# A change to a kernel

A Trainium2 kernel in Tile for eight cores. Each change is traced through the code before it is run; then its result is given, and at the end why.

## The inputs

From the reference program:

~~~python
D_MODEL = 2048
BATCH = 1
SEQ = 1024
DEPTH = 1
CHUNK = 64
Q_BLOCK = 128
N_MIXERS = 4
BRANCH = D_MODEL
EPS = 1e-6
NEG_INF = -1e30
DIFF_V_DIM = 256
DIFF_HEADS = BRANCH // DIFF_V_DIM
DIFF_QK_DIM = DIFF_V_DIM // 2
BAND_HEAD_DIM = 64
BAND_HEADS = BRANCH // BAND_HEAD_DIM
BAND_PAST_CHUNKS = 8
BAND_PAST = BAND_PAST_CHUNKS * CHUNK
BAND_LEN = BAND_PAST + CHUNK
REL_CLIP = 256
FOX_HEAD_DIM = 128
FOX_HEADS = BRANCH // FOX_HEAD_DIM
POOL_WINDOWS = (2, 4, 8, 16)
POOL_GROUP = BRANCH // len(POOL_WINDOWS)
kernel_name = "hybrid_interleaved_streaming_encoder"
_drawn_inputs = setup_float32
def setup_float32(seed: int = 0) -> dict:
    key = jax.random.key(0)
    ks = jax.random.split(key, 24)
    f32 = jnp.float32
    def nrm(k, shape, scale):
        return jax.random.normal(k, shape, f32) * scale
    D, W = D_MODEL, BRANCH
    return {
        "x": nrm(ks[0], (BATCH, SEQ, D), 1.0),
        "c": nrm(ks[1], (BATCH, D), 1.0),
        "ada_w": nrm(ks[2], (DEPTH, D, 3 * D), 0.5 * D ** -0.5),
        "ada_b": nrm(ks[3], (DEPTH, 3 * D), 0.02),
        "norm_pre": 1.0 + nrm(ks[4], (DEPTH, D), 0.05),
        "norm_post": 1.0 + nrm(ks[5], (DEPTH, D), 0.05),
        "diff_w_in": nrm(ks[6], (D, 4 * W), D ** -0.5),
        "diff_w_out": nrm(ks[7], (W, D), W ** -0.5),
        "diff_lambda_q1": nrm(ks[8], (DIFF_QK_DIM,), 0.1),
        "diff_lambda_k1": nrm(ks[9], (DIFF_QK_DIM,), 0.1),
        "diff_lambda_q2": nrm(ks[10], (DIFF_QK_DIM,), 0.1),
        "diff_lambda_k2": nrm(ks[11], (DIFF_QK_DIM,), 0.1),
        "diff_subln": 1.0 + nrm(ks[12], (DIFF_V_DIM,), 0.05),
        "band_w_in": nrm(ks[13], (D, 4 * W), D ** -0.5),
        "band_w_out": nrm(ks[14], (W, D), W ** -0.5),
        "band_rel_bias": nrm(ks[15], (BAND_HEADS, 2 * REL_CLIP + 1), 0.5),
        "fox_w_in": nrm(ks[16], (D, 4 * W + FOX_HEADS), D ** -0.5),
        "fox_w_out": nrm(ks[17], (W, D), W ** -0.5),
        "fox_forget_bias": 2.0 + nrm(ks[18], (FOX_HEADS,), 0.5),
        "pool_w_in": nrm(ks[19], (D, 2 * W), D ** -0.5),
        "pool_w_out": nrm(ks[20], (W, D), W ** -0.5),
        "pool_group_w": nrm(ks[21], (len(POOL_WINDOWS), POOL_GROUP, POOL_GROUP), POOL_GROUP ** -0.5),
        "pool_scale": 1.0 + nrm(ks[22], (W,), 0.1),
    }
def setup_float32(seed=0):
    import zlib
    import numpy as np
    out = dict(_drawn_inputs(seed))
    spreads = {}
    factors = {'norm_pre': 3.249,
     'norm_post': 3.669,
     'diff_lambda_q1': 6.293,
     'diff_lambda_k1': 8.0,
     'diff_lambda_q2': 6.444,
     'diff_lambda_k2': 5.28,
     'diff_subln': 4.149}
    for name, (base, spread) in spreads.items():
        noise = np.random.default_rng([zlib.crc32(name.encode()), seed]).standard_normal(out[name].shape)
        drawn = base * np.exp(spread * noise) if base else spread * noise
        out[name] = __import__('jax').numpy.asarray(drawn.astype(out[name].dtype))
    for name, factor in factors.items():
        out[name] = (out[name] * factor).astype(out[name].dtype)
    return out
def setup_inputs():
    return {k: jnp.asarray(v).astype(jnp.bfloat16) for k, v in setup_float32(0).items()}
~~~

## The kernel

This version passes the check below.

~~~python
from contextlib import ExitStack
import concourse.bass as bass
from concourse import mybir
from concourse.libnrt import PhysicalAddress, get_dma_mask_from_physical, logical_to_physical_core_id
ALL = [list(range(8))]
ACT = mybir.ActivationFunctionType
ALU = mybir.AluOpType
AX = mybir.AxisListType
BF = mybir.dt.bfloat16
F32 = mybir.dt.float32
D = 2048
S = 1024
KT = 16
EPS = 1e-6
LAMBDA_INIT = 0.8 - 0.6
QK_SCALE = 128 ** -0.5
def input_shard_spec():
    eight = ("core_a", "core_b", "hbm")
    return {"c": (None, eight), "ada_w": (None, eight, None)}
def kernel(tc, ins, outs):
    nc = tc.nc
    out = outs[0]
    x = ins["x"][0]
    ada_w = ins["ada_w"][0]
    ada_b = ins["ada_b"]
    w_in = ins["diff_w_in"]
    w_out = ins["diff_w_out"]
    with ExitStack() as ctx:
        const = ctx.enter_context(tc.sbuf_pool(name="const", bufs=1))
        big = ctx.enter_context(tc.sbuf_pool(name="big", bufs=1))
        wk = ctx.enter_context(tc.sbuf_pool(name="wk", bufs=2))
        st = ctx.enter_context(tc.sbuf_pool(name="st", bufs=4))
        early_ctx = ExitStack()
        early = early_ctx.enter_context(tc.sbuf_pool(name="early", bufs=1))
        ps_acc = ctx.enter_context(tc.psum_pool(name="ps_acc", bufs=2))
        ps_s = ctx.enter_context(tc.psum_pool(name="ps_s", bufs=2))
        ps_o = ctx.enter_context(tc.psum_pool(name="ps_o", bufs=2))
        def acc(shape, dt, name):
            return ps_acc.tile(shape, dt, name=name, tag="acc")
        def spb(shape, dt, name):
            return ps_s.tile(shape, dt, name=name, tag="sp")
        def ob(shape, dt, name):
            return ps_o.tile(shape, dt, name=name, tag="o")
        qkT = big.tile([128, 4, S], BF, name="qkT")
        v_sb = big.tile([128, 8, 256], BF, name="v_sb")
        zg = big.tile([128, 8, 256], BF, name="zg")
        gs = const.tile([128, 256], BF, name="gs")
        hT = big.tile([128, 64, 16, KT], BF, name="hT")
        orecv = [big.tile([128, 8, 2, 2, 16], BF, name=f"orecv{b}") for b in range(4)]
        xr = early.tile([128, 2, 8, 2, 8, 16], BF, name="xr")
        hA = early.tile([128, KT, 256], BF, name="hA")
        mall = const.tile([128, 9, 32], F32, name="mall")
        gall = const.tile([68, 512], BF, name="gall")
        w_sb = big.tile([128, KT, 4, 256], BF, name="w_sb", tag="w_sb")
        ww = w_in.rearrange("(kt p) n -> p kt n", p=128)
        aw = ada_w.rearrange("(kt p) n -> p kt n", p=128)
        xres = big.tile([128, 4, 512], BF, name="xres")
        rows = early.tile([1, 512], BF, name="rows")
        adag = early.tile([128, 2, D], BF, name="adag")
        def h_tile(t, k):
            return hA[:, k, t * 128:(t + 1) * 128] if t < 2 else hT[:, t * 8:(t + 1) * 8, :, k]
        def evac_v(t, p):
            nc.vector.tensor_copy(v_sb[:, t, :], p)
        def evac_z(t, p):
            tz = wk.tile([128, 256], F32, name="tz")
            nc.scalar.activation(tz[:], p, ACT.Tanh, scale=0.5)
            nc.vector.scalar_tensor_tensor(zg[:, t, :], tz[:], 1.0, p, ALU.add, ALU.mult)
        def sub_gain(t):
            nc.gpsimd.tensor_tensor(zg[:, t, :], zg[:, t, :], gs[:], ALU.mult)
        def proj(t, ga, gb, bank=acc):
            p = bank([128, (gb - ga) * 256], F32, "pvz")
            for k in range(KT):
                nc.tensor.matmul(p[:], lhsT=h_tile(t, k), rhs=w_sb[:, k, ga:gb, :],
                                 start=(k == 0), stop=(k == KT - 1))
            return p
        def load_w(g, k0, k1):
            nc.sync.dma_start(out=w_sb[:, k0:k1, g, :], in_=ww[:, k0:k1, bass.ds(c0 + g * D, 256)])
        def after(dst, src):
            nc.vector.tensor_copy(dst, src)
        start = ExitStack()
        start.enter_context(tc.manual_schedule())
        ident = const.tile([128, 128], BF, name="ident")
        nc.gpsimd.memset(ident[:], 0.0)
        nc.gpsimd.affine_select(
            out=ident[:], in_=ident[:], pattern=[[-1, 128]], compare_op=ALU.not_equal,
            fill=1.0, base=0, channel_multiplier=1)
        eps = const.tile([128, 1], F32, name="eps")
        nc.vector.memset(eps[:], EPS)
        half = const.tile([128, 1], F32, name="half")
        nc.vector.memset(half[:], -0.5)
        ones = const.tile([1, 128], BF, name="ones")
        nc.vector.memset(ones[:], 1.0)
        onesf = const.tile([1, 128], F32, name="onesf")
        nc.vector.memset(onesf[:], 1.0)
        quad = const.tile([128, 4, 32], F32, name="quad")
        nc.vector.tensor_reduce(quad[:, 0, :], ident[:].rearrange("p (b i) -> p i b", i=32), axis=AX.X, op=ALU.add)
        nc.vector.tensor_copy(quad[:, 1:4, :], quad[:, 0:1, :].to_broadcast([128, 3, 32]))
        quadb = const.tile([128, 4, 32], BF, name="quadb")
        nc.vector.tensor_copy(quadb[:], quad[:])
        mcol = const.tile([128, 1], F32, name="mcol")
        nc.vector.tensor_reduce(mcol[:], ident[:].rearrange("p (s j) -> p s j", j=16)[:, :, 0:8], axis=AX.XY, op=ALU.add)
        nc.vector.tensor_scalar(mcol[:], mcol[:], -1e30, None, ALU.mult)
        selg = const.tile([68, 4, 1], F32, name="selg")
        nc.vector.tensor_reduce(selg[:, :, 0], ident[0:68, 0:68].rearrange("p (m g) -> p g m", g=4), axis=AX.X,
                                op=ALU.add)
        sel = const.tile([68, 4, 32], BF, name="sel")
        nc.vector.tensor_copy(sel[:], selg[:].to_broadcast([68, 4, 32]))
        cs = const.tile([2, 128], BF, name="cs")
        cg = const.tile([48, 128], BF, name="cg")
        ada = early.tile([128, 2, 2 * D], BF, name="ada")
        xown = early.tile([128, D], BF, name="xown")
        nc.gpsimd.dma_start(out=cs[:], in_=ins["c"][0].rearrange("(a b) -> a b", b=128))
        pid_act = nc.scalar.partition_id()
        nc.scalar.dma_start(out=xown[:].unsqueeze(1),
                            in_=x.rearrange("(p r) c -> p r c", r=8)[:, bass.ds(pid_act, 1), :])
        nc.scalar.dma_start(out=cg[0:16, :], in_=ins["norm_pre"][0].rearrange("(a b) -> a b", b=128))
        nc.scalar.dma_start(out=cg[16:48, :], in_=ada_b[0, 0:2 * D].rearrange("(a b) -> a b", b=128))
        ends = [6, 9, 13, 17, 21, 25, 29, 32]
        for a, z in zip([0] + ends, ends):
            nc.sync.dma_start(out=ada[:, :, a * 128:z * 128], in_=aw[:, :, a * 128:z * 128])
            if a == 0:
                pid = nc.sync.partition_id()
                c0 = nc.sync.snap(pid * 256)
        load_w(2, 0, 2)
        cc1 = ExitStack()
        cc = cc1.enter_context(tc.collective(
            replica_groups=ALL,
            shared_outs=[xr[:], hT[:], mall[:, 0:8, :], gall[0:64, :]] + [o[:] for o in orecv[0:3]], sems=12))
        sem_mod, sem_gate, sem_gate2, sem_h01, sem_h47 = cc.sems[0:5]
        sem_h = cc.sems[5:7]
        sem_x = cc.sems[7:9]
        sem_o = list(cc.sems[9:12])
        csp = ob([128, 2], BF, "csp")
        nc.tensor.transpose(csp[:], cs[:], ident[0:2, 0:2])
        th = const.tile([128, 2], F32, name="th")
        nc.scalar.activation(th[:], csp[:], ACT.Tanh, scale=0.5)
        cact = const.tile([128, 2], BF, name="cact")
        nc.vector.tensor_scalar(th[:], th[:], 0.5, 0.5, ALU.mult, ALU.add)
        nc.vector.tensor_tensor(cact[:], th[:], csp[:], ALU.mult)
        mp = acc([128, 32], F32, "mp")
        def mod_cols(n0, n1):
            for n in range(n0, n1):
                for k in range(2):
                    nc.tensor.matmul(mp[:, n:n + 1], lhsT=ada[:, k, n * 128:(n + 1) * 128], rhs=cact[:, k:k + 1],
                                     start=(k == 0), stop=(k == 1))
        mod_cols(0, 9)
        cgp = ob([128, 48], BF, "cgp")
        nc.tensor.transpose(cgp[:], cg[:], ident[0:48, 0:48])
        mod_cols(9, 13)
        ss = st.tile([128, 1], F32, name="ss")
        sq = st.tile([128, 2], F32, name="sq")
        xh = xown[:].rearrange("p (a b) -> p a b", a=2)
        xn = early.tile([128, 2, 1024], BF, name="xn")
        xl = early.tile([128, 2, 1024], BF, name="xl")
        nc.scalar.activation(xl[:, 0, :], xh[:, 0, :], ACT.Square, scale=D ** -0.5, accum_out=sq[:, 0:1])
        nc.vector.scalar_tensor_tensor(xl[:, 1, :], xh[:, 1, :], 1.0 / D, xh[:, 1, :], ALU.mult, ALU.mult,
                                       accum_out=sq[:, 1:2])
        nc.vector.scalar_tensor_tensor(ss[:], sq[:, 0:1], EPS, sq[:, 1:2], ALU.add, ALU.add)
        npre = const.tile([128, KT], F32, name="npre")
        nc.vector.tensor_copy(npre[:], cgp[:, 0:16])
        nc.vector.tensor_copy(mall[:, 8, 0:16], cgp[:, 16:32])
        nc.vector.tensor_scalar(mall[:, 8, 16:32], cgp[:, 32:48], 1.0, None, ALU.add)
        rs = st.tile([128, 1], F32, name="rs")
        nc.gpsimd.tensor_tensor(rs[:], ss[:], half[:], ALU.pow)
        for q in range(2):
            nc.vector.tensor_scalar(xn[:, q, :], xh[:, q, :], rs[:], None, ALU.mult)
        tx = ob([128, KT, 32], BF, "tx")
        for k in range(KT):
            nc.tensor.transpose(tx[:, k, :], xn[0:32, k // 8, (k % 8) * 128:(k % 8) * 128 + 128], ident[0:32, 0:32])
            if k == 7:
                mod_cols(13, 17)
        mod_cols(17, 21)
        xs = early.tile([128, 2, 2, 8, 16], BF, name="xs")
        def gather_x(q):
            nc.vector.tensor_copy(xs[:, q], tx[:, q * 8:(q + 1) * 8, :].rearrange("p k (t j) -> p t k j", t=2))
        def send_x(q):
            m = cc.remote_dma_broadcast_einops(
                xr[:, q].rearrange("p r t k j -> p r (t k j)"), xs[:, q].rearrange("p t k j -> p (t k j)"),
                remote_sem=sem_x[q], repeat="R p c -> S p R c")
            cc.wait_inc(sem_x[q], m, acquire=[xr[:, q]])
        def low(q, e):
            c = slice(e * 512, (e + 1) * 512)
            nc.vector.scalar_tensor_tensor(xl[:, q, c], xh[:, q, c], rs[:], xn[:, q, c], ALU.mult, ALU.subtract)
        low(0, 0)
        gather_x(0)
        send_x(0)
        xp = [spb([128, 8, 128], F32, "tp") for q in range(2)]
        mpart = const.tile([128, 32], F32, name="mpart")
        def full(q, ka, kb):
            for kk in range(ka, kb):
                for i, part in enumerate((xn, xl)):
                    nc.tensor.matmul(xp[q][:, kk, :], lhsT=part[:, q, kk * 128:(kk + 1) * 128], rhs=ident[:],
                                     start=(i == 0), stop=(i == 1))
        full(0, 0, 4)
        mod_cols(21, 25)
        low(0, 1)
        low(1, 0)
        mod_cols(25, 29)
        mod_cols(29, 32)
        after(w_sb[0:1, 2:10:2, 2, 0:1], xl[0:1, 0, 512:516])
        load_w(2, 2, 4)
        load_w(2, 4, 8)
        load_w(2, 8, 12)
        nc.vector.tensor_copy(mpart[:], mp[:])
        low(1, 1)
        full(0, 4, 8)
        n = cc.remote_dma_broadcast_einops(mall[:, 0:8, :], mpart[:], remote_sem=sem_mod, repeat="R p c -> S p R c")
        cc.wait_inc(sem_mod, n, acquire=[mall[:, 0:8, :]])
        gather_x(1)
        full(1, 0, 8)
        mod = const.tile([128, 32], F32, name="mod")
        nc.vector.tensor_reduce(mod[:], mall[:].rearrange("p r m -> p m r"), axis=AX.X, op=ALU.add)
        after(w_sb[0:1, 12:16:2, 2, 0:1], mod[0:1, 0:2])
        for k in range(12, KT, 2):
            load_w(2, k, k + 2)
        bcol = mod[:, 0:16]
        acol = const.tile([128, KT], F32, name="acol")
        nc.vector.tensor_tensor(acol[:], mod[:, 16:32], npre[:], ALU.mult)
        def modulate(t, engines):
            for k, e in engines:
                dst = hA[:, k, t * 128:(t + 1) * 128].rearrange("p (r j) -> p r j", j=16)
                src = xr[:, k // 8, :, t, k % 8, :]
                if e == "A":
                    nc.scalar.activation(dst, src, ACT.Identity, scale=acol[:, k:k + 1], bias=bcol[:, k:k + 1])
                else:
                    eng = nc.vector if e == "D" else nc.gpsimd
                    eng.tensor_scalar(dst, src, acol[:, k:k + 1], bcol[:, k:k + 1], ALU.mult, ALU.add)
        def send_h(ta, tb, ho, sem):
            m = cc.remote_dma_broadcast_einops(
                hT[:, ta * 8:tb * 8].rearrange("p (t r) j k -> p t r (j k)", r=8),
                ho[:].rearrange("p t j k -> p t (j k)"),
                remote_sem=sem, repeat="R p t c -> S p t R c")
            cc.wait_inc(sem, m, acquire=[hT[:, ta * 8:tb * 8]])
        def cols(c, n):
            return c.unsqueeze(1).to_broadcast([128, n, c.shape[1]])
        def own_h(ta, tb, name):
            n = (tb - ta) * 16
            ho = early.tile([128, tb - ta, 16, KT], BF, name=name)
            hm = early.tile([128, 32, KT], F32, name=name + "m", tag="hm")
            for q in range(2):
                nc.vector.tensor_tensor(
                    hm[:, 0:n, q * 8:(q + 1) * 8],
                    xp[q][:, :, ta * 16:tb * 16].rearrange("p k j -> p j k"),
                    cols(acol[:, q * 8:(q + 1) * 8], n), ALU.mult)
            nc.vector.tensor_tensor(ho[:].rearrange("p t j k -> p (t j) k"), hm[:, 0:n], cols(bcol, n), ALU.add)
            return ho
        h47 = early.tile([128, 4, 16, KT], BF, name="h47")
        def own_h47(k0, k1):
            for k in range(k0, k1):
                src = xp[k // 8][:, k % 8, 64:128].rearrange("p (t j) -> p t j", j=16)
                nc.scalar.activation(h47[:, :, :, k], src, ACT.Identity, scale=acol[:, k:k + 1], bias=bcol[:, k:k + 1])
        def pair(c):
            p = [acc([128, 256], F32, "pvz") for t in range(2)]
            def part(t, ka, kb):
                for k in range(ka, kb):
                    nc.tensor.matmul(p[t][:], lhsT=h_tile(t, k), rhs=w_sb[:, k, c:c + 1, :],
                                     start=(k == 0), stop=(k == KT - 1))
            return p, part
        def mod_units(e, *units):
            for t, k in units:
                modulate(t, [(k, e)])
        mod_units("D", (0, 0), (0, 2), (1, 0), (1, 2), (1, 3))
        mod_units("A", (0, 1), (1, 1), (0, 4), (0, 6), (1, 4), (1, 6))
        mod_units("P", (0, 3))
        send_x(1)
        mod_units("P", (0, 5), (0, 7), (1, 5))
        h2 = own_h(2, 3, "h2")
        send_h(2, 3, h2, sem_h[0])
        mod_units("P", (1, 7))
        h3 = own_h(3, 4, "h3")
        send_h(3, 4, h3, sem_h[1])
        after(w_sb[0:1, 0:16:8, 3, 0:1], h3[0:1, 0, 0, 0:2])
        load_w(3, 0, 8)
        load_w(3, 8, KT)
        after(w_sb[0:1, 0, 1, 0:1], h3[0:1, 0, 0, 0:1])
        load_w(1, 0, KT)
        mod_units("D", (0, 11), (1, 9), (1, 8), (1, 11), (0, 13), (0, 15), (1, 13), (1, 15))
        mod_units("A", (0, 8), (0, 10), (1, 10), (0, 12), (1, 12))
        mod_units("P", (0, 9), (0, 14), (1, 14))
        v01, part = pair(2)
        part(0, 0, 4)
        part(1, 0, 4)
        part(0, 4, 8)
        part(1, 4, 8)
        part(0, 8, 12)
        part(1, 8, 12)
        part(0, 12, 16)
        part(1, 12, 16)
        evac_v(0, v01[0][:])
        evac_v(1, v01[1][:])
        own_h47(0, 4)
        h01 = own_h(0, 2, "h01")
        send_h(0, 2, h01, sem_h01)
        after(w_sb[0:1, 0, 0, 0:1], h01[0:1, 0, 0, 0:1])
        load_w(0, 0, KT)
        own_h47(4, KT)
        send_h(4, 8, h47, sem_h47)
        evac_v(2, proj(2, 2, 3, ob)[:])
        evac_v(3, proj(3, 2, 3)[:])
        for i, nme in enumerate(("q1", "k1", "q2", "k2")):
            nc.sync.dma_start(out=rows[:, i * 128:(i + 1) * 128], in_=ins["diff_lambda_" + nme][:].unsqueeze(0))
        nc.sync.dma_start(out=gs[:], in_=ins["diff_subln"][:].unsqueeze(0).to_broadcast([128, 256]))
        gpost = const.tile([128, 512], BF, name="gpost")
        nc.sync.dma_start(out=gpost[:], in_=ins["norm_post"][0].rearrange("(g c) -> g c", g=4).unsqueeze(1)
                          .to_broadcast([4, 32, 512]))
        nc.sync.dma_start(out=adag[:], in_=aw[:, :, 2 * D:])
        nc.sync.dma_start(out=gall[64:68, :], in_=ada_b[0, 2 * D:].rearrange("(a b) -> a b", b=512))
        for g in range(4):
            for b in range(4):
                nc.sync.dma_start(
                    out=xres[g * 32:(g + 1) * 32, b, :].unsqueeze(1),
                    in_=x.rearrange("(b p r) c -> b p r c", b=4, r=8)[b, :, bass.ds(pid, 1), g * 512:(g + 1) * 512])
        z01, part = pair(3)
        part(0, 0, 8)
        part(1, 0, 8)
        part(0, 8, 16)
        evac_z(0, z01[0][:])
        part(1, 8, 16)
        evac_z(1, z01[1][:])
        for t in range(2, 4):
            evac_z(t, proj(t, 3, 4)[:])
        def qk_steps(b):
            for m in ((2, 3, 0, 1) if b == 0 else (0, 2, 1, 3)):
                p = acc([128, 512], F32, "pqk")
                g, mm = divmod(m, 2)
                for k in range(KT):
                    nc.tensor.matmul(p[:], lhsT=w_sb[:, k, g, mm * 128:(mm + 1) * 128],
                                     rhs=hT[:, b * 32:(b + 1) * 32, :, k],
                                     start=(k == 0), stop=(k == KT - 1))
                    if k == KT - 1:
                        nc.scalar.activation(qkT[:, m, b * 512:(b + 1) * 512], p[:], ACT.Copy,
                                             scale=QK_SCALE if g == 0 else 1.0)
                    yield
        def scores(i):
            nk = (i + 1) * 128
            sums = st.tile([128, 2], F32, name="sums")
            mx = st.tile([128, 2], F32, name="mx")
            if i < 4:
                sp = spb([128, 1024], F32, "sp")
                maps = [sp[:, 0:nk], sp[:, 512:512 + nk]]
            else:
                maps = [spb([128, 1024], F32, "sp")[:, 0:nk] for m in range(2)]
            for m in range(2):
                for c in range(0, nk, 512):
                    w = min(512, nk - c)
                    nc.tensor.matmul(maps[m][:, c:c + w], lhsT=qkT[:, m, i * 128:(i + 1) * 128],
                                     rhs=qkT[:, 2 + m, c:c + w], start=True, stop=True)
            for mm in ([sp[:].rearrange("p (m c) -> p m c", m=2)] if i < 4 else [mp.unsqueeze(1) for mp in maps]):
                hidden = mm[:, :, nk - 128:nk].rearrange("p m (s j) -> p m s j", j=16)[:, :, :, 8:16]
                nc.vector.tensor_scalar(hidden, hidden, mcol[:], None, ALU.add)
            if i < 4:
                nc.vector.tensor_reduce(mx[:], sp[:].rearrange("p (m c) -> p m c", m=2)[:, :, 0:nk], axis=AX.X,
                                        op=ALU.max, negate=True)
            else:
                for m in range(2):
                    nc.vector.tensor_reduce(mx[:, m:m + 1], maps[m], axis=AX.X, op=ALU.max, negate=True)
            P = []
            for m in range(2):
                pm = wk.tile([128, S], BF, name=f"pm{m}")
                nc.scalar.activation(pm[:, 0:nk], maps[m], ACT.Exp, bias=mx[:, m:m + 1],
                                     accum_out=sums[:, m:m + 1])
                P.append(pm)
            tot = st.tile([128, 2], F32, name="tot")
            nc.vector.reciprocal(tot[:], sums[:])
            nl = st.tile([128, 1], F32, name="nl")
            nc.vector.tensor_tensor(nl[:], tot[:, 1:2], neglam[:], ALU.mult)
            nc.vector.tensor_scalar(P[1][:, 0:nk], P[1][:, 0:nk], nl[:], None, ALU.mult)
            nc.vector.scalar_tensor_tensor(P[0][:, 0:nk], P[0][:, 0:nk], tot[:, 0:1], P[1][:, 0:nk],
                                           ALU.mult, ALU.add)
            return (P[0],)
        def probs(i, at):
            nk = (i + 1) * 128
            atp = ob([128, S], BF, "atp")
            for kb in range(i + 1):
                nc.tensor.transpose(atp[:, kb * 128:(kb + 1) * 128], at[:, kb * 128:(kb + 1) * 128], ident[:])
            aT = wk.tile([128, S], BF, name="aT")
            nc.scalar.copy(aT[:, 0:nk], atp[:, 0:nk])
            return aT
        def attend(i, cc, aT):
            op = ob([128, 256], F32, "op")
            for kb in range(i + 1):
                nc.tensor.matmul(op[:], lhsT=aT[:, kb * 128:(kb + 1) * 128], rhs=v_sb[:, kb, :],
                                 start=(kb == 0), stop=(kb == i))
            oss = st.tile([128, 1], F32, name="oss")
            junk2 = wk.tile([128, 256], BF, name="junk2", tag="jk")
            nc.scalar.activation(junk2[:], op[:], ACT.Square, scale=1.0 / 16, accum_out=oss[:])
            nc.vector.tensor_scalar(oss[:], oss[:], EPS, None, ALU.add)
            ors = st.tile([128, 1], F32, name="ors")
            nc.gpsimd.tensor_tensor(ors[:], oss[:], half[:], ALU.pow)
            og = wk.tile([128, 256], BF, name="og")
            nc.vector.scalar_tensor_tensor(og[:], op[:], ors[:], zg[:, i, :], ALU.mult, ALU.mult)
            return og
        def give(i, cc, og):
            otp = ob([128, 2, 128], BF, "otp")
            for m in range(2):
                nc.tensor.transpose(otp[:, m, :], og[:, m * 128:(m + 1) * 128], ident[:])
            ot = wk.tile([128, 8, 2, 16], BF, name="ot", bufs=8)
            with tc.high_priority():
                nc.scalar.copy(ot[:], otp[:].rearrange("p m (s j) -> p s m j", j=16))
            b, t = divmod(i, 2)
            with tc.high_priority():
                n = cc.remote_dma_broadcast_einops(orecv[b][:, :, :, t], ot[:], remote_sem=sem_o[b],
                                                   rearrange="R p S m j -> S p R m j")
            if t == 1:
                cc.wait_inc(sem_o[b], 2 * n, acquire=[orecv[b][:]])
            return ot[0:1, 0, 0, 0:1]
        G = const.tile([128, 512], BF, name="G")
        def gate():
            gp = acc([128, 512], F32, "gp")
            for k in range(2):
                for q in range(4):
                    nc.tensor.matmul(gp[q * 32:(q + 1) * 32, :], lhsT=cact[:, k:k + 1].to_broadcast([128, 32]),
                                     rhs=adag[:, k, q * 512:(q + 1) * 512],
                                     start=(k == 0), stop=(k == 1), tile_position=(0, q * 32))
            grow = wk.tile([128, 512], BF, name="grow", tag="jk")
            nc.vector.tensor_copy(grow[:], gp[:])
            glow = wk.tile([128, 512], BF, name="glow", tag="jk")
            nc.vector.tensor_tensor(glow[:], gp[:], grow[:], ALU.subtract)
            for i, (src, sem) in enumerate(((grow, sem_gate), (glow, sem_gate2))):
                n = cc.remote_dma_broadcast_einops(gall[i * 32:(i + 1) * 32, :], src[::32, :], remote_sem=sem,
                                                   repeat="R p c -> S (R p) c")
                cc.wait_inc(sem, n, acquire=[gall[i * 32:(i + 1) * 32, :]])
        def gate2():
            gb = acc([128, 512], F32, "gb")
            nc.tensor.matmul(gb[:], lhsT=sel[:].rearrange("q g i -> q (g i)"), rhs=gall[:], start=True, stop=True)
            nc.vector.tensor_tensor(G[:], gb[:], gpost[:], ALU.mult)
        mid = [(range(1, 6), range(0, 2)), (range(1, 6), range(2, 4)), (range(6, 8), range(0, 4))]
        pieces = [[(range(1, 8), range(0, 4))], mid, mid,
                  [(range(1, 6), range(g, g + 1)) for g in range(4)]
                  + [(range(6, 8), range(0, 2)), (range(6, 8), range(2, 4))]]
        def to_rank0(b, fin):
            mine = out[0].rearrange("(b p r) c -> b p r c", b=4, r=8)[b, :, 0]
            nc.sync.dma_start(out=mine.rearrange("i (g c) -> g i c", g=4), in_=fin[:])
            for arm in tc.SwitchCoreId([mybir.EngineType.Pool, mybir.EngineType.SP], n=512):
                rank = arm.logical % 8
                node = arm.node_id_4
                dst = logical_to_physical_core_id(arm.logical - rank, node)
                pa = PhysicalAddress.from_phys(dst, node_id=node)
                mask = get_dma_mask_from_physical(arm.pa.phys, dst)
                for g in range(4 if rank else 0):
                    (sem,) = [m for (rr, gg), m in zip(pieces[b], sem_f[b]) if rank in rr and g in gg]
                    cc.remote_dma(every[b * 32:(b + 1) * 32, rank, g * 512:(g + 1) * 512],
                                  fin[g * 32:(g + 1) * 32, :], remote_sem=sem,
                                  pid=pa.pnc, routing_id=pa.rid, dma_engine_mask=mask)
                if rank == 0:
                    for (rr, gg), sem in zip(pieces[b], sem_f[b]):
                        ra, rz = rr[0], rr[-1] + 1
                        c = slice(gg[0] * 512, (gg[-1] + 1) * 512)
                        cc.wait_inc(sem, len(gg) * sum(engines[ra:rz]),
                                    acquire=[every[b * 32:(b + 1) * 32, ra:rz, c]])
                        nc.sync.dma_start(
                            out=out[0].rearrange("(b p r) c -> b p r c", b=4, r=8)[b, :, ra:rz, c],
                            in_=every[b * 32:(b + 1) * 32, ra:rz, c])
        phys = [logical_to_physical_core_id(r, 0) for r in range(8)]
        engines = [bin(get_dma_mask_from_physical(p, phys[0])).count("1") for p in phys]
        def vz_steps(t):
            p = acc([128, 512], F32, "pvz")
            for k in range(KT):
                nc.tensor.matmul(p[:], lhsT=h_tile(t, k), rhs=w_sb[:, k, 2:4, :], start=(k == 0), stop=(k == KT - 1))
                if k == KT - 1:
                    nc.scalar.copy(v_sb[:, t, :], p[:, 0:256])
                    evac_z(t, p[:, 256:512])
                    sub_gain(t)
                yield
        def out_steps(b, ys, cuts=(0, 512)):
            ys[b] = []
            for c, z in zip(cuts, cuts[1:]):
                w = z - c
                yp = spb([128, 1024], F32, "yp") if b % 2 and not c else acc([128, 512], F32, "yp")
                ys[b].append(yp[:, 0:w])
                for k in range(KT):
                    for g in range(4):
                        nc.tensor.matmul(yp[g * 32:(g + 1) * 32, 0:w], lhsT=orecv[b][:, k // 2, k % 2].rearrange("p t j -> p (t j)"),
                                         rhs=wo[k // 2][:, k % 2, g * 512 + c:g * 512 + c + w],
                                         start=(k == 0), stop=(k == KT - 1), tile_position=(0, g * 32))
                    yield
        def norm_a(b, part=0, c=slice(0, 512), made=None):
            y = ys[b][part]
            yss = st.tile([128, 1], F32, name="yss")
            yg = made[0][2] if made else wk.tile([128, 512], F32, name="yg")
            junk3 = wk.tile([128, 512], BF, name="junk3", tag="jk")
            nc.scalar.activation(junk3[:, c], y, ACT.Square, scale=D ** -0.5, accum_out=yss[:])
            if b == 3 and part == 1:
                nc.vector.tensor_tensor(yg[:, c], y, G[:, c], ALU.mult)
                return made + [(quad, yss[:], yg)]
            yhl = st.tile([128, 2], BF, name="yhl")
            nc.vector.tensor_copy(yhl[:, 0:1], yss[:])
            nc.vector.tensor_tensor(yhl[:, 1:2], yss[:], yhl[:, 0:1], ALU.subtract)
            nc.vector.tensor_tensor(yg[:, c], y, G[:, c], ALU.mult)
            return [(quadb, yhl[:, 0:1], yg), (quadb, yhl[:, 1:2], yg)]
        def norm_b(b, made):
            ssp = ob([128, 1], F32, "ssp")
            for i, (qd, yss, yg) in enumerate(made):
                if b == 0:
                    nc.tensor.matmul(ssp[:], lhsT=qd[:].rearrange("p g i -> p (g i)"), rhs=yss,
                                     start=(i == 0), stop=(i == len(made) - 1))
                for g in range(4 if b else 0):
                    nc.tensor.matmul(ssp[g * 32:(g + 1) * 32, :], lhsT=qd[:, g, :], rhs=yss,
                                     start=(i == 0), stop=(i == len(made) - 1), tile_position=(0, g * 32))
            yrs = st.tile([128, 1], F32, name="yrs")
            nc.scalar.activation(yrs[:], ssp[:], ACT.Abs_reciprocal_sqrt, bias=eps[:])
            fin = wk.tile([128, 512], BF, name="fin", bufs=4)
            nc.vector.scalar_tensor_tensor(fin[:], yg[:], yrs[:], xres[:, b, :], ALU.mult, ALU.add)
            return fin
        def step(it, n):
            for _ in range(n):
                next(it)
        lprod = early.tile([1, 2, 128], F32, name="lprod")
        lqk4 = rows[:, 0:512].rearrange("p (a b c) -> p a b c", a=2, b=2)
        nc.vector.tensor_tensor(lprod[:], lqk4[:, :, 0, :], lqk4[:, :, 1, :], ALU.mult)
        ls = const.tile([1, 2], F32, name="ls")
        nc.vector.reduce_sum(ls[:], lprod[:], axis=AX.X)
        le = const.tile([1, 2], F32, name="le")
        nc.scalar.activation(le[:], ls[:], ACT.Exp)
        lam1 = const.tile([1, 1], F32, name="lam1")
        nc.vector.tensor_tensor(lam1[:], le[:, 1:2], le[:, 0:1], ALU.subtract)
        nc.vector.tensor_scalar(lam1[:], lam1[:], -LAMBDA_INIT, None, ALU.add)
        lamb = const.tile([1, 2], BF, name="lamb")
        nc.vector.tensor_copy(lamb[:, 0:1], lam1[:])
        nc.vector.tensor_tensor(lamb[:, 1:2], lam1[:], lamb[:, 0:1], ALU.subtract)
        f = qk_steps(0)
        step(f, 36)
        lamp = ob([128, 1], F32, "lamp")
        for i in range(2):
            nc.tensor.matmul(lamp[:], lhsT=ones[:], rhs=lamb[:, i:i + 1], start=(i == 0), stop=(i == 1))
        neglam = const.tile([128, 1], F32, name="neglam")
        nc.vector.tensor_copy(neglam[:], lamp[:])
        nc.gpsimd.tensor_scalar(gs[:], gs[:], 0.5 * (1.0 - LAMBDA_INIT), None, ALU.mult)
        for t in range(4):
            sub_gain(t)
        step(f, 16)
        gate()
        step(f, 12)
        start.close()
        PE_ONLY = {mybir.EngineType.PE}
        early_ctx.close()
        late = ctx.enter_context(tc.sbuf_pool(name="late", bufs=1, reuse_waits="tile"))
        wov = w_out.rearrange("(kt p) n -> p kt n", p=128)
        wo = []
        def load_wo(fence):
            k = 2 * len(wo)
            wot = late.tile([128, 2, D], BF, name=f"wo{k}")
            if fence is not None:
                after(wot[0:1, 0, 0:1], fence)
            nc.sync.dma_start(out=wot[:], in_=wov[:, k:k + 2, :])
            wo.append(wot)
        with tc.manual_schedule(engines=PE_ONLY):
            load_wo(None)
            load_wo(None)
            f = qk_steps(1)
            step(f, 3)
            S0 = scores(0)
            S1 = scores(1)
            step(f, 11)
            A0 = probs(0, *S0)
            step(f, 4)
            o = attend(0, cc, A0)
            S2 = scores(2)
            step(f, 6)
            A1 = probs(1, *S1)
            og = give(0, cc, o)
            load_wo(og)
            load_wo(og)
            step(f, 6)
            o = attend(1, cc, A1)
            S3 = scores(3)
            step(f, 10)
            A2 = probs(2, *S2)
            og = give(1, cc, o)
            load_wo(og)
            load_wo(og)
            step(f, 7)
            o = attend(2, cc, A2)
            step(f, 6)
            A3 = probs(3, *S3)
            og = give(2, cc, o)
            load_wo(og)
            load_wo(og)
            step(f, 2)
            gate2()
            step(f, 2)
            o = attend(3, cc, A3)
            step(f, 7)
            give(3, cc, o)
            f = vz_steps(4)
            step(f, 3)
            S4 = scores(4)
            step(f, 13)
            f = vz_steps(5)
            S5 = scores(5)
            step(f, 6)
            A4 = probs(4, *S4)
            step(f, 5)
            o = attend(4, cc, A4)
            step(f, 5)
            f = vz_steps(6)
            S6 = scores(6)
            step(f, 7)
            A5 = probs(5, *S5)
            give(4, cc, o)
            step(f, 4)
            o = attend(5, cc, A5)
            step(f, 5)
            f = vz_steps(7)
            step(f, 4)
            S7 = scores(7)
            give(5, cc, o)
            step(f, 6)
            A6 = probs(6, *S6)
            step(f, 6)
        cc1.close()
        every = big.tile([128, 8, D], BF, name="every", tag="w_sb")
        ys = {}
        with tc.collective(replica_groups=ALL, shared_outs=[orecv[3][:], every[:]], sems=14) as cc:
            sem_o.append(cc.sems[0])
            sem_f = [cc.sems[1:2], cc.sems[2:5], cc.sems[5:8], cc.sems[8:14]]
            with tc.manual_schedule(engines={mybir.EngineType.PE, mybir.EngineType.DVE, mybir.EngineType.SP}):
                o = attend(6, cc, A6)
                f0 = out_steps(0, ys)
                step(f0, 12)
                A7 = probs(7, *S7)
                give(6, cc, o)
                step(f0, 4)
                n0 = norm_a(0)
                f1 = out_steps(1, ys)
                step(f1, 5)
                fin0 = norm_b(0, n0)
                o = attend(7, cc, A7)
                to_rank0(0, fin0)
                step(f1, 9)
                give(7, cc, o)
                step(f1, 2)
                n1 = norm_a(1)
                f2 = out_steps(2, ys)
                step(f2, 6)
                to_rank0(1, norm_b(1, n1))
                step(f2, 10)
                n2 = norm_a(2)
                f3 = out_steps(3, ys, cuts=(0, 384, 512))
                step(f3, 6)
                to_rank0(2, norm_b(2, n2))
                step(f3, 10)
                n3 = norm_a(3, 0, slice(0, 384))
                step(f3, 16)
                to_rank0(3, norm_b(3, norm_a(3, 1, slice(384, 512), n3)))
~~~

## The check

Each version is built for the chip and then run in the instruction-level simulator with its race detector on. The run must end, and the outputs must be finite and agree with the reference within bounds. A version can fail by a data race, a semaphore race, a deadlock, NaN or inf, wrong values, a read of memory that it has not written, or a refusal by the build. The simulator fills memory that was never written with NaN and refuses most reads of bytes that still belong to an earlier tile. Tile gives a tile its slot at its first write; tiles of one tag take their slots in the order in which the code first writes them, while other ready work may be reordered; a deadlock over slots is found when the kernel is built.

## Change 1, to the kernel above

~~~diff
--- before.py
+++ after.py
@@ -384,9 +384,8 @@
             oss = st.tile([128, 1], F32, name="oss")
             junk2 = wk.tile([128, 256], BF, name="junk2", tag="jk")
             nc.scalar.activation(junk2[:], op[:], ACT.Square, scale=1.0 / 16, accum_out=oss[:])
-            nc.vector.tensor_scalar(oss[:], oss[:], EPS, None, ALU.add)
             ors = st.tile([128, 1], F32, name="ors")
-            nc.gpsimd.tensor_tensor(ors[:], oss[:], half[:], ALU.pow)
+            nc.gpsimd.tensor_scalar(ors[:], oss[:], EPS, -0.5, ALU.add, ALU.pow)
             og = wk.tile([128, 256], BF, name="og")
             nc.vector.scalar_tensor_tensor(og[:], op[:], ors[:], zg[:, i, :], ALU.mult, ALU.mult)
             return og
~~~

### Trace

1. The diff has one hunk, in `attend`. The line `nc.vector.tensor_scalar(oss[:], oss[:], EPS, None, ALU.add)` goes. The line `nc.gpsimd.tensor_tensor(ors[:], oss[:], half[:], ALU.pow)` becomes `nc.gpsimd.tensor_scalar(ors[:], oss[:], EPS, -0.5, ALU.add, ALU.pow)`. Buffers: `oss` and `ors`, both [128, 1] F32 from `st` (bufs=4, SBUF). No PSUM bank, explicit semaphore, tag or shape changes. `half` loses one reader.

2. Arithmetic. Before: oss = mean square + 1e-6 in place, then ors = oss ** half, with `half` set by `nc.vector.memset(half[:], -0.5)`. After: (oss + 1e-6) ** -0.5. The operand order of `tensor_scalar(out, in, s1, s2, op0, op1)` matches other lines, such as `nc.vector.tensor_scalar(th[:], th[:], 0.5, 0.5, ALU.mult, ALU.add)`, which gives 0.5*th + 0.5. So op0 is add with EPS and op1 is pow with -0.5, and pow has the stream as base, as the tensor form had `oss` as base. The value is the same up to rounding.

3. Is the operand legal on its engine? GpSimd may not touch PSUM. `oss` and `ors` are `st` tiles, and `st` is `tc.sbuf_pool`. `op`, the PSUM tile, is read only by `nc.scalar.activation` and `nc.vector.scalar_tensor_tensor`, both unchanged. The GpSimd engine already runs a two-op `tensor_scalar` with pointer scalars in `modulate` (`eng = nc.vector if e == "D" else nc.gpsimd`), and one with an immediate on `gs`. It already runs `ALU.pow` through `tensor_tensor`. The new combination is pow as the second op of an immediate-scalar form. The Trainium skill does not say which ALU ops the GpSimd `tensor_scalar` takes; the immediates are fp32, as the Vector page states for scalar operands, and both tiles are F32. No printed line forbids the pair, though this stays the one open point.

4. Who writes `oss` before the new read? `nc.scalar.activation(junk2[:], op[:], ACT.Square, scale=1.0 / 16, accum_out=oss[:])` writes all 128 partitions of the single column. Before, the chain was ACT to DVE to Pool; now it is ACT to Pool. The first read falls on Pool in the new line, and the tracked read-after-write on `oss` makes Pool wait on the ACT instruction. Is the accumulator write part of what is tracked? The removed DVE line read the same `oss` straight after the same ACT instruction, and `tot` reads `sums` that way as well, so the output is an ordinary dependency. The bytes are written under that name.

5. Scheduling. `attend` runs for i=0..5 under `manual_schedule(engines=PE_ONLY)` and for i=6, 7 under PE, DVE and SP. In the second block DVE follows code order; removing one DVE instruction that stood before `og` only shortens that list. For i=6 DVE's next attend instruction is `og`, waiting on Pool's `ors`, which waits on ACT's Square, which waits on PE's last matmul into `op`. Could a cycle arise with Pool? The DVE add was a step between ACT and Pool; removing it removes an edge and adds none from Pool to DVE that was not there, since `og` already needed `ors`. Pool in `to_rank0` runs in `SwitchCoreId` arms; `attend(7)` precedes `to_rank0(0, fin0)` in the code, and its Pool line needs no product of the switch. No wait loop closes.

6. Slots. `st` tags are variable names: `oss` and `ors` each rotate over 4 slots. First write of `oss` is still ACT's accumulator, of `ors` still Pool. For i=0, 3, 4, 7 the slots are 0, 3, 0, 3. At i=4 the `oss` slot is released when i=0's Pool read ends, which was also among the old accessors. Same-tag order is unchanged, so slot reuse stays guarded.

7. The waits that left with the removed line: DVE waiting on ACT for `oss`, and Pool waiting on DVE. Does `og` on DVE lean on that lost DVE wait for `op`? It reads PSUM `op`, written by PE, and reads the bank ACT read for Square. `og` waits for `ors` from Pool, which completed after ACT's instruction; Tile also tracks the PE write and same-bank access of two engines. The PSUM page warns that ACT and DVE reads of one bank collide; here `og` follows Square through `ors`, so the reads cannot overlap.

8. GpSimd cores: the Trainium skill (GPSIMD engine page) warns that Pool instructions are no barrier between cores. The new instruction is elementwise, each core reading its own 16 partitions of what ACT wrote, so nothing crosses cores.

9. `half` is still read at `nc.gpsimd.tensor_tensor(rs[:], ss[:], half[:], ALU.pow)`, so its memset keeps a reader.

10. Weighing: the riskiest new access is Pool's read of `oss` straight from ACT's accumulator, closed by the tracked dependency on `accum_out=oss[:]`. The residue is whether the builder and simulator take add followed by pow on GpSimd with immediates; nothing printed speaks against it. The forecast is a pass with the same values.

Verdict before the run: it passes the check (chance of passing: 88 in 100).

### Result

The version was refused by the build.

~~~text
AssertionError: tensor_scalar on nc.gpsimd: op0=add and op1=pow must each be one of bypass, add, subtract, mult, max, min, is_equal, is_gt, is_ge, is_le, is_lt, the Pool engine's TENSOR_SCALAR op set (neuron-cc: NCC_IXCG966 "Instruction engine check failed (Pool)"; a bit-vector op pair is a Vector-engine-only form there, NCC_IBIR766). not_equal and the bit-vector ops run on nc.vector.tensor_scalar; divide, pow, mod and abs_max on neither engine's tensor_scalar
~~~

## Trying a fix

The build refuses the `tensor_scalar` that change 1 put into `attend`: `nc.gpsimd.tensor_scalar(ors[:], oss[:], EPS, -0.5, ALU.add, ALU.pow)`. The message names op0=add and op1=pow. Add is in the Pool engine's listed op set and pow is not, and pow is refused in `tensor_scalar` on the Vector engine as well. Step 3 left that pair open. A repair has to compute (oss + EPS) ** -0.5 without pow in a `tensor_scalar`, and still without the removed Vector instruction. Pool can add EPS with an immediate and then raise to `half` through `tensor_tensor`, the form that `rs` uses in the set-up. `Abs_reciprocal_sqrt` on ScalarE would do it in one instruction, but moves the step off Pool and changes its approximation. No other printed `tensor_scalar` uses pow.

~~~diff
--- before.py
+++ after.py
@@ -386,5 +386,6 @@
             nc.scalar.activation(junk2[:], op[:], ACT.Square, scale=1.0 / 16, accum_out=oss[:])
             ors = st.tile([128, 1], F32, name="ors")
-            nc.gpsimd.tensor_scalar(ors[:], oss[:], EPS, -0.5, ALU.add, ALU.pow)
+            nc.gpsimd.tensor_scalar(oss[:], oss[:], EPS, None, ALU.add)
+            nc.gpsimd.tensor_tensor(ors[:], oss[:], half[:], ALU.pow)
             og = wk.tile([128, 256], BF, name="og")
             nc.vector.scalar_tensor_tensor(og[:], op[:], ors[:], zg[:, i, :], ALU.mult, ALU.mult)
~~~

Add with no second op is within Pool's listed set, and the pow line is the one that built before. Both instructions cover the same 128 partitions, so each Pool core reads only what it wrote itself, and Tile tracks `oss` from ScalarE through both. Slots and their first writers stay as they were, and the values match the original up to rounding. The small risk left is a changed order of other Pool work; a pass is expected. Chance of passing: 95 in 100.

The patched version passed the check.

The pass confirms that pow builds on Pool in `tensor_tensor`, and that the add may move to Pool. The patch cures the fault, though it was not run on a chip. It keeps the Vector step out of `attend` and gives up the single fused instruction. The forecast's "reads only what it wrote itself" is false: the add reads ScalarE's `oss`, and pow also reads `half`, set by `nc.vector.memset`.

## Why change 1 failed

What decides the case is the pair of ALU op and instruction form on the Pool engine, not the operands' memory, shape and dtype. The rule comes from the build's message. Before the change, pow stood only in `nc.gpsimd.tensor_tensor(ors[:], oss[:], half[:], ALU.pow)` and in the same form for `rs`, with the exponent in a tile, so no `tensor_scalar` asked for it.

On a chip. The build refuses this version, so no program exists and nothing reaches a chip.

The trace in hindsight. Step 3 went wrong. It reached the right place, calling "pow as the second op of an immediate-scalar form" the new combination, and then let it go with "No printed line forbids the pair". The absence of a prohibition was taken as permission, and step 10 repeated that.

Its precedents did not cover the pair: the printed Pool `tensor_scalar` calls use mult and add (`modulate`) or mult alone (`gs`), and pow on Pool appears only in `tensor_tensor`. The code also hinted at the limit: `half` is a [128, 1] tile of -0.5 kept solely as the exponent operand of two `tensor_tensor` pow calls, for `rs` and `ors`, where an immediate would have been simpler. That is a hint, not the op list itself.

Step 4's direct dependency of Pool on ScalarE for `oss` holds, and the patched version keeps it. Step 6's slots hold too.

To carry over. When an ALU op moves from `tensor_tensor` to `tensor_scalar` on the Pool engine, check it against the op set of that instruction form: pow passes in the first form here and is refused in the second.
